# A change to a kernel

A Trainium2 kernel in raw Bass. Each change is traced through the code before it is run; then its result is given, and at the end why.

## The inputs

From the reference program:

~~~python
D_MODEL = 1024
BATCH = 1
SEQ = 256
DEPTH = 2
HEAD_DIM = 64
Q_BLOCK = 128
GLA_HEADS = 4
GLA_DK = 64
GLA_DV = 128
GLA_GATE_RANK = 16
GLA_GATE_TAU = 16.0
GLA_CHUNK = 64
DSA_HEADS = 8
IDX_HEADS = 8
IDX_DIM = 64
DSA_TOPK_MAX = 256
FOX_HEADS = 8
FORGET_BIAS_MEAN = 2.0
DIL_HEADS = 8
DIL_PATTERNS = ((128, 1), (512, 4), (2048, 16))
REL_BUCKETS = 32
REL_MAX_DIST = 2048
REL_HEADS = 8
D_FF = 2816
N_EXPERTS = 8
TOP_K = 2
D_FF_EXPERT = 3584
ALPHA = (2 * DEPTH) ** 0.25
BETA = (8 * DEPTH) ** -0.25
LN_EPS = 1e-5
AB_SPLITS = (GLA_HEADS * GLA_DK, GLA_HEADS * GLA_DK, GLA_HEADS * GLA_DV, GLA_HEADS * GLA_DV, GLA_GATE_RANK,
             DSA_HEADS * HEAD_DIM, DSA_HEADS * HEAD_DIM, DSA_HEADS * HEAD_DIM,
             IDX_HEADS * IDX_DIM, IDX_DIM, IDX_HEADS)
CD_SPLITS = (FOX_HEADS * HEAD_DIM, FOX_HEADS * HEAD_DIM, FOX_HEADS * HEAD_DIM, FOX_HEADS,
             DIL_HEADS * HEAD_DIM, DIL_HEADS * HEAD_DIM, DIL_HEADS * HEAD_DIM)
W_AB = sum(AB_SPLITS)
def setup_inputs(seed=0):
    out = dict(first_inputs(seed))
    for name, value in second_inputs(seed + 1).items():
        if name != "x":
            out[name + "_2"] = value
    return out
def setup_inputs(seed=0):
    import zlib
    import numpy as np
    out = dict(_drawn_inputs(seed))
    spreads = {}
    factors = {'b_gate_a': 4.054,
     'g_norm_a': 8.0,
     'b_forget': 33.664,
     'mix_norm_g_2': 5.167,
     'conv_b_2': 9.813,
     'conv_ln_g_2': 18.81,
     'conv_ln_b_2': 19.562,
     'ffn_norm_g_2': 3.972,
     'final_norm_g_2': 7.738}
    for name, (base, spread) in spreads.items():
        noise = np.random.default_rng([zlib.crc32(name.encode()), seed]).standard_normal(out[name].shape)
        drawn = base * np.exp(spread * noise) if base else spread * noise
        out[name] = jnp.asarray(drawn.astype(out[name].dtype))
    for name, factor in factors.items():
        out[name] = (out[name] * factor).astype(out[name].dtype)
    return out
~~~

## The kernel

This version passes the check below. Parts that the changes do not touch are left out, as marked.

~~~python
import concourse.bass as bass
from concourse import mybir
from contextlib import ExitStack
F32 = mybir.dt.float32
F32R = mybir.dt.float32r
I32 = mybir.dt.int32
U32 = mybir.dt.uint32
ALU = mybir.AluOpType
ACT = mybir.ActivationFunctionType
AX = mybir.AxisListType
P = 128
T = 256
TT = T // P
# ... lines 14 to 21 left out
NE = 8
# ... lines 23 to 32 left out
STEPS_ROUTER = 39
# ... lines 34 to 43 left out
def turn_unit(c):
    return up_unit(c + 1) if c < NCH_M - 1 else L_BODY - 5
# ... lines 46 to 55 stand in the diff
CD_VALUES = [3, 4, 5, 6, 7, 8, 9, 10, 13, 14, 15, 16, 18, 19, 20, 21]
CD_OUT_TURNED = [8, 14, 20, 22]
# ... lines 58 to 88 left out
B2_ORDER = [B2[n] + 256 * i for i in range(2) for n in ("a", "g")] + [B2[n] + 256 * i for i in range(2) for n in ("q", "k", "v")]
def build(nc, x_in, ln_g, ln_b, rel_table, w_in_ab, w_gate_a, b_gate_a, g_norm_a, w_out_ab, w_in_cd,
# ... lines 91 to 97 stand in the diff
            return ctx.enter_context(nc.sbuf_tensor(name, shape, dt))
        def sem(name):
            return ctx.enter_context(nc.semaphore(name))
# ... lines 101 to 111 left out
        ident = sb("ident", [P, P])
# ... lines 113 to 115 left out
        iota = sb("iota", [P, P])
# ... lines 117 to 148 left out
        small = sb("small", [P, 256])
        rstd_t = sb("rstd", [P, 8])
# ... lines 151 to 158 stand in the diff
        bank = [psum[:, i, :] for i in range(8)]
# ... lines 160 to 165 stand in the diff
        relrow = gA.rearrange("p h n -> p (h n)")[0:8, 0:3 * REL].rearrange("p (a n) -> p a n", a=3)
        gz = pr[:, 0, :].rearrange("p (t n) -> p t n", t=2)
# ... lines 168 to 188 left out
        mg = tk.rearrange("p c t -> p (c t)")[:, FM:2 * FM]
        upper_half = [wh[:, 0, :], wh[:, 1, :], wh3[:, :]]
# ... lines 191 to 201 stand in the diff
        rinv = small[:, 240:256]
        stat = small[:, 40:64]
        mv = small[:, 64:72]
        token = small[:, 72:74]
        top8 = small[:, 76:84]
        ms = small[:, 84:92]
# ... lines 208 to 214 stand in the diff
        rl = small[:, 164:180]
        topf = small[:, 180:188]
        trip_f = small[:, 190:192]
        lf = small[:, 192:208]
        flz = small[:, 208:224]
        fla = small[:, 224:240]
        best = rsum[:, 0:16]
        oh1 = rsum[:, 16:32]
        besti = rinv
# ... lines 224 to 233 left out
        filled = sem("fills_done")
# ... lines 235 to 246 left out
        step_done = sem("step_done")
        step_evac = sem("step_copied")
# ... lines 249 to 300 left out
        h_low = [sem("gated_lower_0"), sem("gated_lower_1")]
# ... lines 302 to 313 stand in the diff
        xe_ready = sem("gathered_copied")
        home_ready = sem("slot_homes_ready")
        ye_scaled = sem("expert_out_scaled")
        sums_begun = sem("residual_in_sbuf")
        sums_stored = sem("residual_in_dram")
# ... lines 319 to 326 stand in the diff
        rms_sq = sem("squares_ready")
# ... lines 328 to 336 left out
        v_chain = sem("vector_chain")
# ... lines 338 to 350 left out
        class Split:
# ... lines 352 to 355 left out
            def place(self):
# ... lines 357 to 368 left out
        def _(sp):
            at = [0]
            st = [0]
            def load(dst_of, src, j=0, rounds=0):
# ... lines 373 to 376 left out
                elif s_ == 1:
                    last = N0[1] - 1 - (N0[1] - 1 - i) % UNITS
                    sp.wait_ge(taken[0][i], trips * (L_BODY // UNITS) + (last // UNITS + 1))
# ... lines 380 to 433 left out
            trips = sp.value_load(trip_i[0:1, 0:1], min_val=NE, max_val=2 * NE)
# ... lines 435 to 448 left out
        def _(pe):
# ... lines 450 to 455 left out
            def first_of(ins):
                if freed:
                    ins.then_inc(freed.pop(), 1)
# ... lines 459 to 467 left out
            def keep_busy(n, b):
                for _ in range(n):
                    pe.matmul(bank[b].rearrange("p (a j) -> p a j", a=4), spin[:, :], spin[:, :].unsqueeze(1).broadcast_to([P, 4, P]),
                              start=True, stop=True)
# ... lines 472 to 477 left out
            def step_bank():
                j = steps[0]
                steps[0] += 1
                if j >= 2:
                    pe.wait_ge(step_evac, j - 1)
                return bank[6 + j % 2]
            def proj_transposed(middle=None):
# ... lines 485 to 494 left out
                last.then_inc(step_done, 1)
                split_done()
            def proj_natural(middle=None):
# ... lines 498 to 506 left out
                last.then_inc(step_done, 1)
                split_done()
            def narrow(part, c0, n):
# ... lines 510 to 514 left out
                last.then_inc(step_done, 1)
                pe.wait_ge(step_evac, steps[0])
# ... lines 517 to 519 left out
                last.then_inc(step_done, 1)
# ... lines 521 to 543 left out
            def group_scores(g, q, k, forget=False, masked=False):
                G, t, hp, n = step_of(g)
                if g % 4 == 0:
                    pe.wait_ge(step_evac, projected["k", G])
# ... lines 548 to 697 left out
            pe.wait_ge(filled, 4)
# ... lines 699 to 702 left out
            for i, w in enumerate((0, 0, 1)):
# ... lines 704 to 706 left out
                pe.matmul(ps[0:8, 0:REL], rel[:, w, :], onehot[:, i, :], start=True, stop=True).then_inc(step_done, 1)
# ... lines 708 to 711 left out
            for c0, n in ((0, 24), (24, P)):
# ... lines 713 to 716 left out
                last.then_inc(step_done, 1)
            pe.wait_ge(step_evac, steps[0] - 1)
# ... lines 719 to 721 left out
            last.then_inc(step_done, 1)
# ... lines 723 to 727 left out
            last.then_inc(step_done, 1)
            def index_scores(i):
                t, hp, n = i // 4, i % 4, P * (i // 4 + 1)
                if i == 0:
                    pe.wait_ge(step_evac, 8)
# ... lines 733 to 739 left out
            def gate_sums():
# ... lines 741 to 747 left out
                last.then_inc(step_done, 1)
# ... lines 749 to 767 left out
            def gla_outputs():
                pe.wait_ge(gla_Am, 4)
                pe.wait_ge(step_evac, 14)
# ... lines 771 to 810 left out
            pe.wait_ge(step_evac, steps[0])
# ... lines 812 to 836 left out
            for w in range(12):
# ... lines 838 to 846 left out
                if w == 2:
# ... lines 848 to 853 left out
                    last.then_inc(step_done, 1)
                    keep_busy(8, 0)
                    pe.wait_ge(step_evac, steps[0])
                    pe.wait_ge(late_in, 16)
            pe.wait_ge(step_evac, steps[0])
# ... lines 859 to 873 left out
            pe.matmul(ps[0:1, 16:24], ones[:, 0:1], chosen[:, 8:16], start=False, stop=True).then_inc(step_done, 1)
            def gather(n):
                pe.wait_ge(disp_ready, n)
                for k in range(KT):
                    for t in range(TT):
                        last = pe.matmul(bank[6 + k // 4][:, (k % 4) * P:(k % 4 + 1) * P], x[:, t, k * P:(k + 1) * P],
                                         disp[:, t, :], start=(t == 0), stop=(t == 1))
                        first_of(last)
                    if k % 4 == 3:
                        last.then_inc(xe_done, 1)
            def turn_rows(n):
                pe.wait_ge(xe_in, (n - 1) * 16)
                for k in range(KT):
                    last = pe.transpose(bank[6 + k // 4][:, (k % 4) * P:(k % 4 + 1) * P], xe[:, k * P:(k + 1) * P], ident[:, :])
# ... lines 888 to 912 stand in the diff
                u_, loads, i, n = halves.place()
# ... lines 914 to 936 left out
            def expert_down(c, e):
                for j in range(2):
# ... lines 939 to 941 left out
                    for kk in range(2):
                        f = 2 * j + kk
                        for n in range(2):
                            n_ = slice(n * 512, (n + 1) * 512)
                            last = thirds(bank[4 + n][:, :], (h_[:, kk, n_], l_[:, kk, n_]),
                                          (mTh[:, c % 2, f, :], mTl[:, c % 2, f, :]),
                                          c == 0 and f == 0, c == NCH_M - 1 and f == 3, turned=True)
                    if j == 1:
                        last.then_inc(m_down, 1)
# ... lines 951 to 956 stand in the diff
            assert halves.n == LENGTHS[0]
            assert not freed
            freed.append(unit_used)
            with pe.Fori(0, trips) as e:
                halves.at(0, LENGTHS[0], e * L_BODY, e * (L_BODY // UNITS))
                pe.wait_ge(xe_low, e * 2 + 2)
                for c in range(NCH_M):
                    expert_up(c, 0, 0, e)
# ... lines 965 to 979 stand in the diff
                expert_down(NCH_M - 2, e)
                expert_down(NCH_M - 1, e)
            first_of(pe.transpose(bank[0][:, 0:P], ident[:, :], ident[:, :]))
# ... lines 983 to 990 left out
            last.then_inc(step_done, 1)
# ... lines 992 to 1017 left out
            pe.wait_ge(step_evac, steps[0])
# ... lines 1019 to 1040 left out
        def _(act):
# ... lines 1042 to 1044 left out
            def link(ins):
                chain[0] += 1
                ins.then_inc(a_chain, 1)
                act.wait_ge(a_chain, chain[0])
# ... lines 1049 to 1051 left out
            def upper(after=None, count=0):
# ... lines 1053 to 1059 left out
                act.activation(upper_half[i], ring[:, u_, :], ACT.Copy).then_inc(hi_ready[s_], 1)
            def copy_transposed(gs=range(4)):
                for g in gs:
                    trs[0] += 1
                    act.wait_ge(tr_done, trs[0])
                    act.activation(xTh[:, 2 * g:2 * g + 2, :], bank[g].rearrange("p (k t) -> p k t", k=2),
                                   ACT.Copy).then_inc(tr_evac, 1)
            def step_out():
                j = steps[0]
                steps[0] += 1
                act.wait_ge(step_done, j + 1)
                return bank[6 + j % 2]
            def copy_step(dst, func=ACT.Copy, scale=1.0):
                act.activation(dst, step_out().rearrange("p (k t) -> p k t", k=2), func,
                               scale=scale).then_inc(step_evac, 1)
            def log_sigmoid_parts(ps, z, a):
                link(act.activation(z, ps, ACT.Copy))
                act.activation(a, z, ACT.Abs).then_inc(step_evac, 1)
                act.wait_ge(step_evac, steps[0])
# ... lines 1079 to 1091 left out
            def group_copy(g, of):
# ... lines 1093 to 1098 left out
                act.activation(dst, src, ACT.Copy).then_inc(a_pT, 1)
# ... lines 1100 to 1109 left out
            def trio_copy(g):
                act.wait_ge(a_tr, g + 1)
                act.wait_ge(a_pv, g - 1)
                act.activation(pT[:, g % 2, :], bank[2][:, :], ACT.Copy).then_inc(a_pT, 1)
            def out_upper(j, of, turned):
                act.wait_ge(o_turned, turned)
                dst = uTh[:, 2 * j:2 * j + 2, :] if j < 2 else xTh[:, 2 * j:2 * j + 2, :]
                act.activation(dst, of.rearrange("p (k t) -> p k t", k=2), ACT.Copy).then_inc(o_high, 1)
            def silus(s, c, before, shift=0):
# ... lines 1119 to 1121 left out
                for f in range(2):
# ... lines 1123 to 1125 left out
                    act.activation(hs[:, f, :], bank[f][:, T:2 * T], ACT.Copy).then_inc(one_copied[s], 1)
# ... lines 1127 to 1130 left out
                for f in range(2):
# ... lines 1132 to 1134 left out
                    act.activation(hn[:, f, :], bank[2 + f][:, T:2 * T], ACT.Copy).then_inc(up_copied[s], 1)
                upper()
                for f in range(2):
# ... lines 1138 to 1140 left out
                    act.activation(hTh[:, c % 2, f, :], hn[:, f, :], ACT.Copy).then_inc(h_high[s], 1)
            shift_half = [0]
            def deviations(n, of, spare):
                for t in range(TT):
# ... lines 1145 to 1148 left out
                    act.activation(spare[:, t, :], of[:, t, :], ACT.Square, bias=stat[:, c + 2:c + 3], scale=-1.0,
                                   accum_out=ms[:, t:t + 1]).then_inc(dev_ready, 1)
# ... lines 1151 to 1164 left out
            act.dma_start(ident[:, :], c_ident).then_inc(ident_in, 16)
            act.dma_start(rel[0:32, 0, :], rel_table).then_inc(rel_const, 16)
            act.dma_start(rel[0:32, 1, :], rel_bias_2).then_inc(rel_const, 16)
            act.dma_start(onehot[:, :, :], c_onehot).then_inc(rel_const, 16)
# ... lines 1169 to 1172 left out
            for i in range(3):
                act.activation(relrow[:, i, :], step_out()[0:8, 0:REL], ACT.Copy).then_inc(step_evac, 1)
            upper()
            act.wait_ge(small_in, 96)
            act.activation(wnh[:, :], wnraw, ACT.Copy).then_inc(narrow_hi, 1)
# ... lines 1178 to 1188 left out
            act.activation(nt[:, :], step_out()[0:24, 0:T], ACT.Copy).then_inc(step_evac, 1)
            act.activation(kiT[:, :], step_out()[:, 0:T], ACT.Copy).then_inc(step_evac, 1)
            act.activation(wi[:, :, :], step_out()[:, 0:48].rearrange("p (t n) -> p t n", t=2)[:, :, 16:24], ACT.Copy)\
               .then_inc(step_evac, 1)
# ... lines 1193 to 1235 left out
            for w in range(2, AB_UNITS):
# ... lines 1237 to 1254 left out
                if w == 3:
                    copy_step(gT[:, :, :], scale=1.0 / 16.0)
                    act.wait_ge(step_evac, steps[0])
# ... lines 1258 to 1272 left out
            act.activation(nt[0:8, :], step_out()[0:8, 0:T], ACT.Identity, bias=bforget[:, 0:1]).then_inc(step_evac, 1)
# ... lines 1274 to 1281 left out
            for w in range(12):
# ... lines 1283 to 1293 left out
                if w == 2:
                    act.activation(nfT, step_out()[0:8, 0:T], ACT.Copy, scale=-1.0).then_inc(step_evac, 1)
# ... lines 1296 to 1306 left out
            act.activation(nt[0:8, :], step_out()[0:8, 0:T], ACT.Copy).then_inc(step_evac, 1)
            act.activation(rl, step_out()[:, 0:16], ACT.Copy).then_inc(step_evac, 1)
            act.wait_ge(gate_ask, 1)
            act.activation(e2[:, 2:4], e2[:, 0:2], ACT.Exp).then_inc(gate_got, 1)
            ps = step_out()
            link(act.activation(slot, ps[:, 0:16], ACT.Copy))
            act.activation(counts[0:1, :], ps[0:1, 16:24], ACT.Copy).then_inc(step_evac, 1)
            def gathered(n):
                for i in range(2):
# ... lines 1316 to 1325 stand in the diff
            def expert_silu(c, e):
# ... lines 1327 to 1330 left out
            def expert_copy(c, e):
                act.wait_ge(m_tr, e * NCH_M + (c + 1))
                if c >= 2:
                    act.wait_ge(m_down, e * NCH_M + (c - 1))
# ... lines 1335 to 1346 stand in the diff
                upper(unit_used, e * L_BODY + 1)
                expert_out(e)
                for p in range(AHEAD, L_BODY + AHEAD - 1):
                    for c in range(NCH_M):
                        if p == SILU_AT[c]:
                            expert_silu(c, e)
                        if p == COPY_AT[c]:
# ... lines 1354 to 1361 stand in the diff
            halves.at(0, LENGTHS[0] + AHEAD - 1, trips * L_BODY, trips * (L_BODY // UNITS))
            upper(unit_used, trips * L_BODY + 1)
            halves.at(1, 0)
            def squares(waits):
                for t in range(TT):
                    for h_ in range(2):
                        s_ = slice(h_ * 512, (h_ + 1) * 512)
                        act.wait_ge(*waits[2 * t + h_])
                        act.activation(y[:, t, s_], x[:, t, s_], ACT.Square, scale=float(D) ** -0.5,
                                       accum_out=ms[:, 4 + 2 * t + h_:5 + 2 * t + h_]).then_inc(rms_sq, 1)
# ... lines 1372 to 1374 left out
            act.activation(cw[:, :, :], step_out()[:, 0:P].rearrange("p (c j) -> p c j", c=4), ACT.Copy)\
               .then_inc(step_evac, 1)
# ... lines 1377 to 1421 left out
        def _(dve):
            chain = [0]
            norms = [0]
            def link(ins):
                chain[0] += 1
                ins.then_inc(v_chain, 1)
                dve.wait_ge(v_chain, chain[0])
# ... lines 1429 to 1439 left out
            def lower_transposed(gs=range(4)):
                for g in gs:
# ... lines 1442 to 1444 left out
                    dve.tensor_tensor(xTl[:, k, :], bank[g].rearrange("p (k t) -> p k t", k=2),
                                      xTh[:, k, :].bitcast(F32), ALU.subtract).then_inc(tr_low, 1)
# ... lines 1447 to 1458 left out
            def residual(t, dst, alpha, done, n, totals):
# ... lines 1460 to 1463 left out
                if t == 1:
                    dve.nop().then_inc(sums_evac, 1)
# ... lines 1466 to 1469 left out
            def layer_norm(src, *sums):
# ... lines 1471 to 1484 left out
                def normed(t, h_):
                    s_ = slice(h_ * 512, (h_ + 1) * 512)
                    dve.scalar_tensor_tensor(x[:, t, s_], src[:, t, s_], rstd[:, t:t + 1], w[:, 1, s_],
                                             ALU.mult, ALU.add).then_inc(x_ready if t else x_half, 1)
# ... lines 1489 to 1508 left out
            def rms_norm(dst, n_sq, signals, *sums):
# ... lines 1510 to 1512 left out
                def scaled(t, h_):
                    s_ = slice(h_ * 512, (h_ + 1) * 512)
                    dve.scalar_tensor_tensor(dst[:, t, s_], x[:, t, s_], rstd[:, t:t + 1], w[:, s_],
                                             ALU.mult, ALU.mult).then_inc(signals[t], 1)
                if sums:
# ... lines 1518 to 1522 left out
                    dve.nop().then_inc(sums_evac, 1)
# ... lines 1524 to 1533 left out
            def group_add(g, add):
# ... lines 1535 to 1539 left out
                dve.tensor_reduce(negmax[:, 2 * (g % 2):2 * (g % 2) + 2], pairs(lg[:, g % 2, :], n),
                                  AX.X, ALU.max, negate=True).then_inc(a_max, 1)
            def group_normed(G, c0, of, used=None):
# ... lines 1543 to 1545 left out
                dve.tensor_tensor(u[:, :, c0:c0 + 256].rearrange("p t (h d) -> p t h d", h=4),
                                  of.rearrange("p (t h d) -> p t h d", t=2, h=4),
                                  r.rearrange("p (t h) -> p t h", t=2).unsqueeze(3).broadcast_to([P, TT, 4, HD]),
                                  ALU.mult).then_inc(a_done, 1)
            def trio_add(g):
# ... lines 1551 to 1561 left out
                dve.tensor_reduce(negmax[:, 4 * (g % 2):4 * (g % 2) + n], lg[:, g % 2, :].rearrange("p (h n) -> p h n", h=n),
                                  AX.X, ALU.max, negate=True).then_inc(a_max, 1)
            def out_lower(j, of, turned):
                dve.wait_ge(o_high, turned)
                k = slice(2 * j, 2 * j + 2)
                high, low = (uTh, uTl) if j < 2 else (xTh, xTl)
                dve.tensor_tensor(low[:, k, :], of.rearrange("p (k t) -> p k t", k=2),
                                  high[:, k, :].bitcast(F32), ALU.subtract).then_inc(o_low, 1)
            def relative():
                return lambda hp, lo: bias[:, 2 * hp:2 * hp + 2, lo:T]
            def gates(s, c, before, shift=0):
# ... lines 1573 to 1575 left out
                for f in range(2):
                    dve.wait_ge(one_copied[s], ft + f + 1 + shift)
                    dve.tensor_tensor(hs[:, f, :], hs[:, f, :], bank[f][:, 0:T], ALU.add).then_inc(up_added[s], 1)
                lower()
                for f in range(2):
                    dve.wait_ge(up_copied[s], ft + f + 1 + shift)
                    dve.tensor_tensor(hn[:, f, :], hn[:, f, :], bank[2 + f][:, 0:T], ALU.add).then_inc(gate_sum[s], 1)
                for f in range(2):
                    dve.wait_ge(gate_sum[s], ft + f + 1 + shift)
                    dve.wait_ge(silu_done[s], ft + f + 1 + shift)
                    dve.tensor_tensor(hn[:, f, :], hn[:, f, :], hs[:, f, :], ALU.mult).then_inc(gated[s], 1)
# ... lines 1587 to 1602 left out
                    halves.skip()
            dve.memset(rel[32:33, :, :], 1.0)
# ... lines 1605 to 1611 stand in the diff
            lower_transposed()
            for _ in range(2):
                lower()
            dve.wait_ge(narrow_hi, 1)
            dve.tensor_tensor(wnl[:, :], wnraw, wnh[:, :].bitcast(F32), ALU.subtract).then_inc(narrow_lo, 1)
# ... lines 1617 to 1619 left out
            def index_sum(i):
# ... lines 1621 to 1630 left out
                dve.nop().then_inc(idx_acc, 1)
# ... lines 1632 to 1641 left out
            def gla_operands():
                dve.wait_ge(gla_exp, 4)
                dve.wait_ge(step_evac, 12)
# ... lines 1645 to 1651 left out
            def gla_masked():
                dve.wait_ge(rel_out, 48)
                for h in range(4):
                    dve.wait_ge(gla_A, h + 1)
                    dve.tensor_tensor(gA[:, h, 0:T], bank[h][:, 0:T], cum[:, 0, :], ALU.mult)
                    dve.tensor_tensor(gA[:, h, T:384], bank[h][:, T:384], cum[:, 1, P:T], ALU.mult).then_inc(gla_Am, 1)
            def gla_weighted(i):
                dve.wait_ge(step_evac, 18 + i)
# ... lines 1660 to 1675 left out
            def ab_gap(i):
                if i == 4:
                    dve.wait_ge(step_evac, 12)
# ... lines 1679 to 1751 left out
            dve.wait_ge(step_evac, STEPS_ROUTER)
            tiles = [slice(8 * t, 8 * t + 8) for t in range(TT)]
            def both(step):
                for t, s8 in enumerate(tiles):
                    last = step(t, s8)
                link(last)
            both(lambda t, s8: dve.max(best[:, s8], rl[:, s8]))
            both(lambda t, s8: dve.max_index(topi[:, s8], best[:, s8], rl[:, s8]))
            dve.tensor_tensor(e2[:, 0:2], best[:, 1:16:8], best[:, 0:16:8], ALU.subtract).then_inc(gate_ask, 1)
            link(dve.tensor_copy(besti, topi[:, :]))
            both(lambda t, s8: dve.tensor_scalar(oh1[:, s8], iota[:, 0:8], besti[:, 8 * t:8 * t + 1], None, ALU.is_equal))
            both(lambda t, s8: dve.tensor_scalar(oh2[:, s8], iota[:, 0:8], besti[:, 8 * t + 1:8 * t + 2], None, ALU.is_equal))
            dve.tensor_tensor(chosen, oh1, oh2, ALU.add).then_inc(route_ready, 1)
            dve.wait_ge(gate_got, 1)
# ... lines 1766 to 1791 stand in the diff
                    k = slice(4 * i, 4 * i + 4)
                    dve.tensor_tensor(xTl[:, k, 0:P], bank[6 + i].rearrange("p (k t) -> p k t", k=4),
                                      xTh[:, k, 0:P].bitcast(F32), ALU.subtract).then_inc(xe_low, 1)
            def expert_gate(c, e):
                dve.wait_ge(m_silu, e * NCH_M + (c + 1))
                dve.wait_ge(m_two, e * NCH_M + (c + 1))
# ... lines 1798 to 1815 stand in the diff
            trips = dve.value_load(trip_i[0:1, 0:1], min_val=NE, max_val=2 * NE)
            def scatter_last(t):
                dve.wait_ge(sums_back, 32)
                for n in range(2):
                    dve.wait_ge(sc_done, 2 * t + n + 1)
                    s_ = u[:, t, n * 512:(n + 1) * 512]
                    last = dve.scalar_tensor_tensor(s_, s_, 1.0, bank[(6, 2)[t] + n][:, :], ALU.mult, ALU.add,
# ... lines 1823 to 1825 left out
            def expert_low(c, e):
                dve.wait_ge(m_high, e * NCH_M + (c + 1))
                dve.tensor_tensor(mTl[:, c % 2, :, :], bank[2 + c % 2].rearrange("p (f t) -> p f t", f=4),
                                  mTh[:, c % 2, :, :].bitcast(F32), ALU.subtract).then_inc(m_low, 1)
            assert halves.n == LENGTHS[0] + AHEAD - 1
            with dve.Fori(0, trips) as e:
                halves.at(0, LENGTHS[0] + AHEAD - 1, e * L_BODY, e * (L_BODY // UNITS))
                lower()
                for p in range(AHEAD, L_BODY + AHEAD - 1):
                    for c in range(NCH_M):
                        if p == GATE_AT[c]:
                            expert_gate(c, e)
                        if p == COPY_AT[c]:
# ... lines 1839 to 1855 stand in the diff
            rms_norm(u, 0, (x_half, x_ready))
            dve.memset(upad[:, 0:4, 0:CONV - 1], 0.0)
            lower_transposed()
            halves.at(0, LENGTHS[0] + AHEAD - 1, trips * L_BODY, trips * (L_BODY // UNITS))
# ... lines 1860 to 1862 left out
            def glu():
                dve.wait_ge(step_evac, STEPS_GLU)
                dve.tensor_tensor(upad[:, 0:2, CONV - 1:], ta[:, 0:2, :], tb[:, 0:2, :], ALU.mult).then_inc(conv_in, 1)
# ... lines 1866 to 1881 left out
            def b2_gap(i):
# ... lines 1883 to 1895 left out
                if i == 14:
                    assert all(n > m for n, m in zip(tapped[FIRST_TILE:], CONV_MOVED[FIRST_TILE:]))
                    dve.nop().then_inc(conv_moved, 1)
# ... lines 1899 to 1911 left out
            dve.nop().then_inc(conv_done, 1)
# ... lines 1913 to 1921 left out
            for t in range(TT):
# ... lines 1923 to 1925 left out
                dve.scalar_tensor_tensor(nr[:, t, :], nr[:, t, :], rstd[:, t:t + 1], convb,
                                         ALU.mult, ALU.add).then_inc(conv_n, 1)
# ... lines 1928 to 1938 left out
        def _(pool):
            def weights(n, rows):
# ... lines 1941 to 1964 left out
            def link(ins):
                chain[0] += 1
                ins.then_inc(g_chain, 1)
                pool.wait_ge(g_chain, chain[0])
            chain = [0]
            asked = [0]
            for i in range(3):
                pool.wait_ge(step_evac, 1 + i)
                pool.dma_start(rel_rows[i], relrow[:, i, :]).then_inc(rel_out, 16)
            pool.wait_ge(rel_out, 48)
            for i in range(3):
                pool.wait_ge(step_evac, 12 + 2 * i)
                pool.dma_start(rel_dram[i], rel_rows[i].unsqueeze(0).broadcast_to([P, H, REL])).then_inc(rel_spread[i], 16)
# ... lines 1978 to 1983 stand in the diff
            bias_table(1)
            lower(0, 18)
            rstd_tiles()
            weights(1, (ln_g[0, 1:2, :], ln_b[0, 1:2, :]))
            pool.dma_start(rowsel[:, :, :], c_rowsel).then_inc(late_in, 16)
            lower(0, 18 + 3 * NCH_D)
            rstd_tiles()
            weights(2, (ln_g[1, 0:1, :], ln_b[1, 0:1, :]))
# ... lines 1992 to 1999 left out
            weights(3, (ln_g[1, 1:2, :], ln_b[1, 1:2, :]))
            pool.dma_start(mixg, mix_norm_g_2.broadcast_to([P, D])).then_inc(ln_in, 16)
            lower(0, LENGTHS[0])
            pool.dma_start(token, c_token).then_inc(token_in, 16)
            pool.dma_start(sum_rows[T:T + P, :], x[:, 0, :]).then_inc(outs_added, 16)
            for t in range(TT):
                pool.dma_start(x_rows[t * P:(t + 1) * P, :], x[:, t, :]).then_inc(x_saved, 16)
# ... lines 2007 to 2024 stand in the diff
            pool.wait_ge(outs_added, trips * 16 + 16)
            pool.nop().then_inc(pool_saw, 1)
# ... lines 2027 to 2030 left out
            weights(5, (ffn_norm_g_2,))
            pool.wait_ge(conv_in, 1)
            pool.wait_ge(step_evac, STEPS_GLU + 2)
            pool.tensor_tensor(upad[:, 2:4, CONV - 1:], ta[:, 2:4, :], tb[:, 2:4, :], ALU.mult).then_inc(conv_in, 1)
# ... lines 2035 to 2041 left out
def constants():
# ... lines 2043 to 2051 left out
    times = (dist <= 128).astype(int) + (dist % 4 == 0) + (dist % 16 == 0)
    past = dist >= 0
    plain = np.where(past, 0.0, NEG)
    dilated = np.where(past & (times > 0), np.log(np.maximum(times, 1)), NEG)
    rowadd = np.stack([plain, dilated, plain])[None].astype(np.float32)
    onehot = np.ascontiguousarray(np.concatenate([onehot, rowadd], 0))
    rowsel = np.zeros((8, 8, P), np.float32)
# ... lines 2059 to 2064 stand in the diff
        "c_causal": np.where(t[None, :] <= q[:, None], 0.0, NEG).astype(np.float32),
        "c_iota": np.broadcast_to(np.arange(P, dtype=np.float32), (P, P)).copy(),
# ... lines 2067 to 2072 stand in the diff
       "mix_norm_g_2", "w_in_2", "rel_bias_2", "conv_w_2", "conv_b_2", "conv_ln_g_2", "conv_ln_b_2", "w_out_2",
       "ffn_norm_g_2", "w_gate_2", "w_up_2", "w_down_2", "final_norm_g_2"]
def kernel(**inputs):
    import numpy as np
# ... lines 2077 to 2087 left out
~~~

## The check

Each version is built for the chip and then run in the instruction-level simulator with its race detector on. The run must end, and the outputs must be finite and agree with the reference within bounds. A version can fail by a data race, a semaphore race, a deadlock, NaN or inf, wrong values, a read of memory that it has not written, or a refusal by the build. The simulator fills memory that was never written with NaN and refuses most reads of bytes that still belong to an earlier tile.

## Change 1, to the kernel above

~~~diff
--- before.py
+++ after.py
@@ -46,10 +46,7 @@
 SILU_AT = [up_unit(c) + 1 + AHEAD for c in range(NCH_M)]
 GATE_AT = [up_unit(c) + 3 + AHEAD for c in range(NCH_M)]
 COPY_AT = [turn_unit(c) + AHEAD + (c < NCH_M - 1) for c in range(NCH_M)]
-TURNED_AT = 13
-DISPATCH_AT = 20
 GATHERED_AT = up_unit(NCH_M - 1) + 4 + AHEAD
-ROWS_AT = 27
 HOMES_AT = 16
 CD_SCORES = [0, 1, 2, 3, 4, 5, 6, 7, 10, 11, 12, 13, 16, 17, 18, 19]
 CD_TURNED = [2, 3, 4, 5, 6, 7, 8, 9, 12, 13, 14, 15, 17, 18, 19, 20]
@@ -91,7 +88,7 @@
           b_forget, w_out_cd, w1_dense, w3_dense, w2_dense, w_router, w1_moe, w3_moe, w2_moe,
           mix_norm_g_2, w_in_2, rel_bias_2, conv_w_2, conv_b_2, conv_ln_g_2, conv_ln_b_2, w_out_2,
           ffn_norm_g_2, w_gate_2, w_up_2, w_down_2, final_norm_g_2,
-          c_ident, c_cum, c_causal, c_iota, c_onehot, c_rowsel, c_token, out):
+          c_ident, c_cum, c_causal, c_iota, c_onehot, c_rowsel, c_token, c_slots, out):
     ctx = ExitStack()
     with ctx:
         def sb(name, shape, dt=F32):
@@ -151,8 +148,12 @@
         topi = sb("topi", [P, 16], U32)
         trip_i = sb("trip_i", [1, 1], I32)
         half = sb("half", [P, 8])
-        table = sb("table", [P, 2 * NE + 1, 6])
-        cur = sb("cur", [P, 6])
+        cur = sb("cur", [P, 4])
+        row_at = sb("row_at", [P, 4], I32)
+        entry = sb("entry", [P, 4, 3], I32)
+        entry_at = sb("entry_at", [P, 1], I32)
+        slots = sb("slots", [P, 3], I32)
+        places = sb("places", [P, 48])
         slotg = sb("slotg", [P, 1])
         spin = sb("spin", [P, P], F32R)
         psum = ctx.enter_context(nc.psum_tensor("psum", [P, 8, 512], F32))
@@ -160,6 +161,7 @@
         rel_rows = nc.dram_tensor("rel_rows", (3, H, REL), F32, kind="Internal").ap()
         rel_dram = nc.dram_tensor("rel_scratch", (3, P, H, REL), F32, kind="Internal").ap()
         x_rows = nc.dram_tensor("x_rows", (T, D), F32, kind="Internal").ap()
+        slot_rows = nc.dram_tensor("slot_rows", ((2 * NE + 1) * P, 3), I32, kind="Internal").ap()
         sum_rows = nc.dram_tensor("sum_rows", (T + P, D), F32, kind="Internal").ap()
         uf = u.rearrange("p t d -> p (t d)")
         onehot = uf[0:33, 0:3 * REL].rearrange("p (a n) -> p a n", a=3)
@@ -191,11 +193,13 @@
         lower_half = [wl[:, 0, :], wl[:, 1, :], wl3[:, :]]
         disp = nv[:, 0, 0:T].rearrange("p (t j) -> p t j", t=TT)
         dispT = nv[:, 1, 0:T]
-        token_of = topi[:, 0:1]
+        token_of = slots[:, 0:1]
         home = topi[:, 8:9]
         ye = y[:, 0, :]
-        spare_row = small[:, 74:75]
-        from_spare = small[:, 188:190]
+        home_f = small[:, 74:76]
+        position = places[:, 32:36]
+        place = places[:, 36:40]
+        past = places[:, 40:44]
         xe = ta.rearrange("p c t -> p (c t)")
         negmax = small[:, 0:8]
         rsum = small[:, 8:40]
@@ -208,7 +212,6 @@
         e2 = small[:, 92:100]
         rstd8 = rstd_t[:, 0:8]
         rstd = rstd_t[:, 0:2]
-        comb = small[:, 100:116]
         chosen = small[:, 116:132]
         slot = small[:, 132:148]
         oh2 = small[:, 148:164]
@@ -302,12 +305,13 @@
         down_done = [sem("down_done_0"), sem("down_done_1")]
         route_ready = sem("routes_ready")
         trip_ready = sem("trip_ready")
-        cur_ready = sem("expert_columns_ready")
         disp_ready = sem("dispatch_ready")
         x_saved = sem("tokens_in_dram")
         token_in = sem("token_numbers_in")
-        rows_done = sem("slot_tokens_summed")
-        rows_ready = sem("slot_tokens_ready")
+        slots_begun = sem("slot_table_filled")
+        entries_ready = sem("slot_entries_ready")
+        entries_out = sem("slot_entries_in_dram")
+        slots_in = sem("slots_in")
         pool_saw = sem("pool_waits_passed")
         xe_in = sem("expert_rows_in")
         xe_done = sem("gathered")
@@ -319,8 +323,7 @@
         outs_added = sem("expert_out_added_in_dram")
         sums_back = sem("expert_sums_in_sbuf")
         sc_done = sem("scattered")
-        pt_done = sem("dispatch_transposed")
-        pt_ready = sem("dispatch_copied")
+        last_ready = sem("last_slots_matrix_ready")
         moe_done = sem("moe_done")
         conv_moved = sem("conv_sums_in_sbuf")
         conv_turned = sem("conv_transposed")
@@ -888,25 +891,10 @@
                     first_of(last)
                     if k % 4 == 3:
                         last.then_inc(xe_done, 1)
-            def slot_rows(n):
-                pe.wait_ge(disp_ready, n)
-                for t in range(TT):
-                    last = pe.matmul(bank[7][:, 2:3], disp[:, t, :], token[:, t:t + 1], start=(t == 0), stop=(t == 1))
-                    first_of(last)
-                last.then_inc(rows_done, 1)
-            def turn_dispatch(n):
-                for t in range(TT):
-                    first_of(pe.transpose(bank[6][:, t * P:(t + 1) * P], disp[:, t, :], ident[:, :]))
-                for t in range(TT):
-                    last = pe.matmul(bank[7][:, 0:1], disp[:, t, :], cur[:, 4 + t:5 + t], start=(t == 0), stop=(t == 1))
-                for t in range(TT):
-                    last = pe.matmul(bank[7][:, 4:5], disp[:, t, :], from_spare[:, t:t + 1], start=(t == 0), stop=(t == 1))
-                last.then_inc(pt_done, 1)
-            keep_busy(11, 5)
+            keep_busy(4, 5)
             pe.wait_ge(step_evac, steps[0])
             gather(1)
             keep_busy(5, 5)
-            pe.wait_ge(token_in, 16)
             pe.wait_ge(trip_ready, 1)
             trips = pe.value_load(trip_i[0:1, 0:1], min_val=NE, max_val=2 * NE)
             def unit(form):
@@ -951,6 +939,7 @@
                     freed.append(unit_used)
             def scatter(t, b):
                 for h_ in range(2):
+                    pe.wait_ge(last_ready, t + 1)
                     pe.wait_ge(ye_scaled, trips * 2 + (h_ + 1))
                     first_of(pe.matmul(bank[b + h_][:, :], dispT[:, t * P:(t + 1) * P], ye[:, h_ * 512:(h_ + 1) * 512],
                                        start=True, stop=True).then_inc(sc_done, 1))
@@ -965,15 +954,10 @@
                     if c > 0:
                         expert_turn(c - 1, e)
                     expert_up(c, 0, 1, e)
-                    if c == 2:
-                        turn_dispatch(e + 1)
-                    if c == 4:
-                        slot_rows(e + 2)
                     expert_up(c, 1, 0, e)
                     expert_up(c, 1, 1, e)
                     if 1 < c < NCH_M - 1:
                         expert_down(c - 2, e)
-                pe.wait_ge(pt_ready, e + 1)
                 turn_rows(e + 2)
                 expert_down(NCH_M - 3, e)
                 expert_turn(NCH_M - 1, e)
@@ -1316,10 +1300,6 @@
                     act.wait_ge(xe_done, n * 2 + (i - 1))
                     act.activation(xTh[:, 4 * i:4 * i + 4, 0:P], bank[6 + i].rearrange("p (k t) -> p k t", k=4),
                                    ACT.Copy).then_inc(xe_ready, 1)
-            def turned(n):
-                act.wait_ge(pt_done, n)
-                act.activation(dispT[:, :], bank[6][:, 0:T], ACT.Copy)
-                act.activation(slotg[:, :], bank[7][:, 0:1], ACT.Copy).then_inc(pt_ready, 1)
             gathered(1)
             act.wait_ge(trip_ready, 1)
             trips = act.value_load(trip_i[0:1, 0:1], min_val=NE, max_val=2 * NE)
@@ -1335,12 +1315,13 @@
                 act.activation(mTh[:, c % 2, :, :], bank[2 + c % 2].rearrange("p (f t) -> p f t", f=4),
                                ACT.Copy).then_inc(m_high, 1)
             def expert_out(n):
+                act.wait_ge(home_ready, n + 1)
                 act.wait_ge(outs_added, n * 16 + 16)
                 for h_ in range(2):
                     act.activation(ye[:, h_ * 512:(h_ + 1) * 512], bank[4 + h_][:, :], ACT.Copy, scale=slotg[:, 0:1])\
                        .then_inc(ye_scaled, 1)
             assert halves.n == LENGTHS[0] + AHEAD - 1
-            act.wait_ge(filled, 5)
+            act.wait_ge(filled, 4)
             with act.Fori(0, trips) as e:
                 halves.at(0, LENGTHS[0] + AHEAD - 1, e * L_BODY, e * (L_BODY // UNITS))
                 act.activation(flz[:, 0:1], flz[:, 0:1], ACT.Silu)
@@ -1354,8 +1335,6 @@
                             expert_copy(c, e)
                     if p == GATHERED_AT:
                         gathered(e + 2)
-                    if p == TURNED_AT:
-                        turned(e + 1)
                     upper(unit_used, e * L_BODY + (p - AHEAD + 2))
             act.wait_ge(unit_used, trips * L_BODY + 1)
             expert_out(trips)
@@ -1605,7 +1584,7 @@
             dve.memset(ones[:, :], 1.0).then_inc(filled, 1)
             dve.memset(spin[:, :].bitcast(F32), 1.0).then_inc(filled, 1)
             dve.memset(half[:, :], -0.5).then_inc(filled, 1)
-            dve.memset(table[:, :, :], 0.0).then_inc(filled, 1)
+            dve.memset(slotg[:, :], 0.0).then_inc(filled, 1)
             def log_sigmoid(z, a, dst, n):
                 dve.wait_ge(ls_a, n)
                 dve.scalar_tensor_tensor(dst, z, 0.0, a, ALU.min, ALU.subtract).then_inc(ls_b, 1)
@@ -1766,26 +1745,34 @@
             link(dve.tensor_scalar(ms[:, 0:2], e2[:, 2:4], 1.0, None, ALU.add))
             link(dve.reciprocal(ms[:, 2:4], ms[:, 0:2]))
             link(dve.tensor_tensor(ms[:, 4:6], e2[:, 2:4], ms[:, 2:4], ALU.mult))
-            both(lambda t, s8: dve.tensor_scalar(comb[:, s8], oh1[:, s8], ms[:, 2 + t:3 + t], None, ALU.mult))
-            both(lambda t, s8: dve.scalar_tensor_tensor(comb[:, s8], oh2[:, s8], ms[:, 4 + t:5 + t], comb[:, s8],
-                                                        ALU.mult, ALU.add))
-            for r in range(2):
-                e_ = slice(r * 8, r * 8 + 8)
-                both(lambda t, s8: dve.tensor_copy(table[:, e_, 2 + t], chosen[:, s8]))
-                both(lambda t, s8: dve.tensor_copy(table[:, e_, 4 + t], comb[:, s8]))
-            dve.wait_ge(step_evac, STEPS_ROUTER + 1)
-            for r in range(2):
-                both(lambda t, s8: dve.tensor_scalar(table[:, r * 8:r * 8 + 8, t], slot[:, s8], -1.0 - P * r, None, ALU.add))
-            def dispatch(e):
-                dve.tensor_copy(cur[:, :], table[:, bass.ds(e, 1), :].rearrange("p a n -> p (a n)")).then_inc(cur_ready, 1)
-                dve.wait_ge(cur_ready, e + 1)
-                dve.scalar_tensor_tensor(from_spare, token, -float(T), cur[:, 0:2], ALU.add, ALU.subtract)
-                for t in range(TT):
-                    last = dve.tensor_scalar(disp[:, t, :], iota[:, :], cur[:, t:t + 1], cur[:, 2 + t:3 + t],
-                                             ALU.is_equal, ALU.mult)
-                last.then_inc(disp_ready, 1)
+            dve.tensor_copy(cur[:, 2:4], chosen[:, 0:16:8])
+            dve.wait_ge(step_done, STEPS_ROUTER + 1)
+            link(dve.tensor_scalar(cur[:, 0:2], bank[6 + STEPS_ROUTER % 2][:, 0:16:8], -1.0, None, ALU.add))
+            for t in range(TT):
+                last = dve.tensor_scalar(disp[:, t, :], iota[:, :], cur[:, t:t + 1], cur[:, 2 + t:3 + t],
+                                         ALU.is_equal, ALU.mult)
+            last.then_inc(disp_ready, 1)
+            def slot_entries():
+                picked = places[:, 0:32].rearrange("p (a e) -> p a e", e=8)
+                weights = entry.bitcast(F32)
+                dve.wait_ge(token_in, 16)
+                dve.tensor_tensor(places[:, 0:16], oh1, slot, ALU.mult)
+                link(dve.tensor_tensor(places[:, 16:32], oh2, slot, ALU.mult))
+                link(dve.tensor_reduce(position, picked, AX.X, ALU.add))
+                dve.tensor_scalar(past, position, P + 0.5, float((NE - 1) * P), ALU.is_gt, ALU.mult)
+                link(dve.scalar_tensor_tensor(place, besti.rearrange("p (t e) -> p e t", t=TT)[:, 0:2, :], float(P), position,
+                                              ALU.mult, ALU.add))
+                dve.scalar_tensor_tensor(row_at[:, :], place, -1.0, past, ALU.add, ALU.add)
+                for r in range(2):
+                    for f in range(2):
+                        dve.tensor_copy(entry[:, 2 * r:2 * r + 2, f], token)
+                dve.tensor_copy(entry_at[:, :], token[:, 0:1])
+                dve.tensor_scalar(home, token[:, 0:1], float(T), None, ALU.add).then_inc(home_ready, 1)
+                dve.tensor_copy(weights[:, :, 2], ms[:, 2:6]).then_inc(entries_ready, 1)
             def homes(n):
-                dve.tensor_tensor(home, bank[7][:, 4:5], spare_row, ALU.add).then_inc(home_ready, 1)
+                dve.tensor_copy(slotg[:, :], slots[:, 2:3].bitcast(F32))
+                dve.tensor_scalar(entry_at[:, :], entry_at[:, :], float(P), None, ALU.add)
+                dve.tensor_copy(home, slots[:, 1:2]).then_inc(home_ready, 1)
             def lower_gathered(n):
                 for i in range(2):
                     dve.wait_ge(xe_ready, n * 2 + (i - 1))
@@ -1798,18 +1785,13 @@
                 if c >= 1:
                     dve.wait_ge(m_tr, e * NCH_M + c)
                 dve.tensor_tensor(mg, mh, bank[1][:, :], ALU.mult).then_inc(m_gate, 1)
-            dve.wait_ge(token_in, 16)
-            dispatch(0)
+            dve.wait_ge(step_evac, STEPS_ROUTER + 1)
             link(dve.tensor_reduce(trip_f[0:1, 0:1], counts[0:1, :], AX.X, ALU.max))
             link(dve.tensor_scalar(trip_f[0:1, 1:2], trip_f[0:1, 0:1], P + 0.5, float(NE), ALU.is_gt, ALU.mult))
             dve.tensor_scalar(trip_i[:, :], trip_f[0:1, 1:2], float(NE), None, ALU.add).then_inc(trip_ready, 1)
-            dve.tensor_scalar(dispT[:, :], disp.rearrange("p t j -> p (t j)"), 0.0, None, ALU.mult)
-            link(dve.tensor_scalar(spare_row, token[:, 0:1], float(T), None, ALU.add))
-            dve.tensor_copy(home, spare_row).then_inc(home_ready, 1)
-            dve.memset(slotg[:, :], 0.0).then_inc(filled, 1)
-            dve.wait_ge(filled, 5)
             lower()
             lower_gathered(1)
+            slot_entries()
             for t in range(TT):
                 dve.tensor_scalar(u[:, t, :], x[:, t, :], ALPHA, None, ALU.mult).then_inc(sums_begun, 1)
             dve.wait_ge(trip_ready, 1)
@@ -1839,17 +1821,17 @@
                             expert_low(c, e)
                     if p == HOMES_AT:
                         dve.wait_ge(outs_added, e * 16 + 32)
-                        dve.wait_ge(pt_done, e + 1)
+                        dve.wait_ge(slots_in, e * 16 + 16)
                         homes(e)
-                    if p == DISPATCH_AT:
-                        dve.wait_ge(pt_done, e + 1)
-                        dispatch(e + 1)
-                    if p == ROWS_AT:
-                        dve.wait_ge(rows_done, e + 1)
-                        dve.tensor_copy(token_of[:, :], bank[7][:, 2:3]).then_inc(rows_ready, 1)
                     if p == GATHERED_AT:
                         lower_gathered(e + 2)
                     lower()
+            dve.wait_ge(home_ready, trips + 1)
+            link(dve.tensor_copy(home_f[:, 0:1], home))
+            link(dve.tensor_scalar(home_f[:, 1:2], home_f[:, 0:1], -float(P), None, ALU.add))
+            for t in range(TT):
+                dve.tensor_scalar(dispT[:, t * P:(t + 1) * P], iota[:, :], home_f[:, t:t + 1], None, ALU.is_equal)\
+                   .then_inc(last_ready, 1)
             for t in range(TT):
                 scatter_last(t)
             layer_norm(u)
@@ -1978,6 +1960,8 @@
                 if i == 0:
                     bias_table(0)
             weights(0, (ln_g[0, 0:1, :], ln_b[0, 0:1, :]))
+            by_expert = "(e p) c -> e (p c)"
+            pool.dma_start(slot_rows.rearrange(by_expert, p=P), c_slots.rearrange(by_expert, p=P)).then_inc(slots_begun, 16)
             pool.wait_ge(filled, 4)
             rstd_of(8)
             pool.wait_ge(a_done, 2)
@@ -2007,18 +1991,30 @@
             pool.wait_ge(trip_ready, 1)
             trips = pool.value_load(trip_i[0:1, 0:1], min_val=NE, max_val=2 * NE)
             pool.wait_ge(x_saved, 32)
+            def next_slots():
+                pool.indirect_dma_start(out=slots[:, :], out_offset=None, in_=slot_rows,
+                                        in_offset=bass.IndirectOffsetOnAxis(ap=entry_at[:, 0:1], axis=0)).then_inc(slots_in, 16)
             for t in range(TT):
                 pool.wait_ge(sums_begun, t + 1)
                 pool.dma_start(sum_rows[t * P:(t + 1) * P, :], u[:, t, :]).then_inc(sums_stored, 16)
             pool.wait_ge(sums_stored, 32)
+            pool.wait_ge(slots_begun, 16)
+            pool.wait_ge(entries_ready, 1)
+            for a in range(4):
+                pool.indirect_dma_start(out=slot_rows, out_offset=bass.IndirectOffsetOnAxis(ap=row_at[:, a:a + 1], axis=0),
+                                        in_=entry[:, a, :], in_offset=None).then_inc(entries_out, 16)
+            pool.wait_ge(entries_out, 64)
+            next_slots()
             with pool.Fori(0, trips) as e:
-                pool.wait_ge(home_ready, e + 1)
                 pool.wait_ge(outs_added, e * 16 + 16)
                 pool.wait_ge(ye_scaled, e * 2 + 2)
                 pool.nop().then_inc(pool_saw, 1)
                 pool.indirect_dma_start(out=sum_rows, out_offset=bass.IndirectOffsetOnAxis(ap=home, axis=0),
                                         in_=ye, in_offset=None, compute_op=ALU.add).then_inc(outs_added, 16)
-                pool.wait_ge(rows_ready, e + 1)
+                pool.wait_ge(home_ready, e + 2)
+                pool.nop().then_inc(pool_saw, 1)
+                next_slots()
+                pool.wait_ge(slots_in, e * 16 + 32)
                 pool.nop().then_inc(pool_saw, 1)
                 pool.indirect_dma_start(out=xe, out_offset=None, in_=x_rows,
                                         in_offset=bass.IndirectOffsetOnAxis(ap=token_of[:, 0:1], axis=0)).then_inc(xe_in, 16)
@@ -2059,6 +2055,7 @@
     for h in range(8):
         rowsel[h, h] = 1
     q = P + np.arange(P)
+    own = np.arange((2 * NE + 1) * P) % P
     return {
         "c_ident": np.eye(P, dtype=np.float32),
         "c_cum": np.ascontiguousarray(cum),
@@ -2067,6 +2064,7 @@
         "c_onehot": onehot,
         "c_rowsel": rowsel,
         "c_token": np.ascontiguousarray(t.astype(np.float32).reshape(TT, P).T),
+        "c_slots": np.stack([0 * own, T + own, 0 * own], 1).astype(np.int32),
     }
 INS = ["x", "ln_g", "ln_b", "rel_table", "w_in_ab", "w_gate_a", "b_gate_a", "g_norm_a", "w_out_ab", "w_in_cd",
        "b_forget", "w_out_cd", "w1_dense", "w3_dense", "w2_dense", "w_router", "w1_moe", "w3_moe", "w2_moe",
~~~

### Trace

1. Hunks in order.
 - Constants: TURNED_AT, DISPATCH_AT, ROWS_AT removed. `c_slots` added.
 - Buffers: `table` removed, `cur` is 4 wide; `row_at`, `entry`, `entry_at`, `slots`, `places` are new, and DRAM `slot_rows` has 17·128 rows of 3 int32. `token_of` moves to `slots[:, 0:1]`; `home_f` takes `small[:, 74:76]`.
 - Semaphores: cur_ready, rows_*, pt_* removed; slots_begun, entries_ready, entries_out, slots_in, last_ready added.
 - PE: `slot_rows`, `turn_dispatch` and the pt_ready and token_in waits go; `scatter` waits last_ready.
 - ACT: `turned` goes; `expert_out` waits home_ready; `filled` 5 becomes 4.
 - DVE: direct expert-0 dispatch, `slot_entries`, new `homes`, final dispT.
 - Pool: table fill, four scatters, `next_slots`.

2. Space: `table` frees 408 B and `cur` 8 B per partition; the new tensors take 16 + 48 + 4 + 12 + 192 = 272 B. Use falls. `home_f` covers the old `spare_row` at 74 and column 75, between `token` (72:74) and `top8` (76:84).

3. Does `filled` still reach 4? The `table` memset becomes a slotg memset with the same increment, and the later slotg memset (the fifth) goes with its waits. Counts agree.

4. Early dispatch: DVE waits `step_done >= STEPS_ROUTER + 1` (40) and reads `bank[6 + 39 % 2]`, bank 7, columns 0 and 8, the slots of expert 0 in both token tiles. ACT takes the same step and reads bank 7 too, unordered with DVE. The Trainium skill's PSUM page counts read against read in one bank and quadrant as a collision on silicon. Does the check see it? The removed code had the same pattern: ACT's `turned` read `bank[7][:, 0:1]` and DVE's `homes` read `bank[7][:, 4:5]`, both after pt_done with nothing between them, and that version passes. So unordered reads alone do not fail this check, though the exposure on hardware is real.

5. Can PE overwrite bank 7 under the DVE read? `gather(1)` waits step_evac for ACT and `disp_ready` 1 for DVE; disp_ready follows the linked read. The first of the two `cur` writes precedes the linked one on the in-order engine, so the scalar reads have both.

6. Values of the entries. `picked` has four groups: oh1·slot for tiles 0 and 1, then oh2·slot for both, so `position` is (rank, tile). `besti.rearrange("p (t e) -> p e t")[:, 0:2, :]` is also (rank, tile). Row = 128·e + position − 1 + past. For position 128, past is 0 and the row is 128e+127; for 129 past is 896 and the row is 128(e+8). Rows are unique over tokens and choices. `ms[:, 2:6]` holds the first-choice weights of tiles 0 and 1, then the second-choice weights: same order. The token columns repeat for both ranks. `link` covers both products, `position` and `place`; `past` precedes the linked `place` on the same queue.

7. Operand legality: `place` is [P,4] while the besti view is [P,2,2], each of four elements per partition. The strided view does not flatten. Whether the builder demands equal shapes is not shown; the same holds for `entry.bitcast(F32)` on a tensor rather than on a slice. Both remain small risks. Float to int32 outputs carry values below 2^24.

8. Table set-up on Pool: fill increments slots_begun by 16, waited before the scatters; `entries_ready` covers row_at, entry and entry_at, all earlier on DVE. Four scatters follow with no wait among them, sharing entries_out, then `wait_ge(entries_out, 64)`. Rows differ, so no bytes overlap by step 6; the total 64 is reached only when all four have landed. A detector that treated each scatter as writing the whole tensor would complain; nothing printed says it does.

9. Trip 0: `next_slots` uses entry_at = p, rows 0..127, slots_in 16. ACT's expert_out(0) needs home_ready 1 (from slot_entries) and scales by slotg 0. Pool scatters to home 256+p after ye_scaled 2; outs_added becomes 32. DVE at p = 16 waits outs_added 32 and slots_in 16, then homes(0): slotg and home for expert 0, entry_at + 128, home_ready 2. Pool waits home_ready 2, fetches expert 1, waits slots_in 32, gathers xe, xe_in 16, which `turn_rows(2)` awaits. Expert 0's rows came from `gather(1)`. No cycle.

10. Did removing Pool's home_ready wait at the loop top leave home unordered? ye_scaled 2e+2 comes from ACT after `act.wait_ge(home_ready, n + 1)`, with n = e, so the order is carried. Overwriting home and slotg in homes(e) needs outs_added 16e+32, after the scatter and ACT's read.

11. Middle trip e = 3: could `next_slots` overwrite `slots` while the previous xe gather reads its indices? It waits home_ready 5, made by homes(3), after DVE's `lower_gathered(4)` in trip 2, which needed xe_ready, xe_done and xe_in 48. The gather had finished. The same chain shows PE had finished reading xe before it is refilled. entry_at is rewritten only after slots_in for the fetch that used it.

12. Banks 6 and 7: with pt_ready gone, `turn_rows(e+2)` follows `pe.wait_ge(xe_low, e * 2 + 2)` at the top of the trip, so DVE and hence ACT have read the previous contents. The removed `first_of` callers only passed a pending `freed`; the neighbouring expert calls follow directly as for other c.

13. Last trip: with trips = 16 the final fetch reads rows 2048..2175 of 2176. With trips 8 it reads rows 1024..1151, filled defaults (token 0, weight 0). homes(trips−1) makes home_ready trips+1, meeting both the ACT and DVE waits. dispT is one where home − 128t equals the column; spare homes ≥ 256 match neither. PE's two last_ready waits follow each dispT write. Bank 6 is free because lower_gathered(trips+1) precedes last_ready on DVE.

14. Initial contents: c_slots is (0, T+own, 0), so unfilled slots have weight 0 and home on spare rows. Scatter-add indices within one trip are unique: distinct tokens, distinct spares. The wrapper that declares `c_slots` as int32 is left out.

15. Weighing: no certain fault was met. The riskiest new accesses are the four unordered scatters, closed by distinct `row_at` values and `wait_ge(entries_out, 64)`, and the rewriting of `slots`, closed by `home_ready` e + 2. What remains is builder strictness on shapes and the detector's grain on indirect writes. The forecast is a pass.

Verdict before the run: it passes the check (chance of passing: 75 in 100).

### Result

The version failed with a data race.

~~~text
PsumBankConflict: PSUM bank conflict (core 0): Activation READ(psum) and the earlier DVE READ(psum) both use PSUM bank 7, partitions 0-31, and nothing orders them: the earlier instruction is DVE instruction #376 and engine Activation is only synchronized with DVE instructions through #371.
Prior Instruction I-7756 : DVE TensorScalarPtr wait:S[step_done]>=40 out=[dt.float32@cur_set:[[4, 128], [1, 2]]] in=[dt.float32@psum_set+3584:[[4096, 128], [8, 2]], -1] op0=AluOpType.add reverse0=False op1=AluOpType.bypass reverse1=False apply_transpose=False is_tensor_scalar_addr=False is_scalar_tensor_tensor=False is_tensor_tensor_scan=False negate_second_output=False  update:S[vector_chain]++1
Current Instruction I-6335 : ACT Activation wait:S[step_done]>=40 out=[dt.float32@small_set+132:[[256, 128], [1, 16]]] in=[dt.float32@psum_set+3584:[[4096, 128], [1, 16]], 0, 1, 0] func=ActivationFunctionType.Copy  update:S[scalar_chain]++1
~~~

## Trying a fix

Step 4 found it: DVE #376, waiting `step_done >= 40`, and the Activation copy into `slot` both read bank 7, with Activation synchronized only through #371. A repair must order them or take one of the two reads off bank 7. Reading `slot` after `step_evac` reaches `STEPS_ROUTER + 1` does so, without delaying ACT.

~~~diff
--- before.py
+++ after.py
@@ -1747,6 +1747,6 @@
             link(dve.tensor_tensor(ms[:, 4:6], e2[:, 2:4], ms[:, 2:4], ALU.mult))
             dve.tensor_copy(cur[:, 2:4], chosen[:, 0:16:8])
-            dve.wait_ge(step_done, STEPS_ROUTER + 1)
-            link(dve.tensor_scalar(cur[:, 0:2], bank[6 + STEPS_ROUTER % 2][:, 0:16:8], -1.0, None, ALU.add))
+            dve.wait_ge(step_evac, STEPS_ROUTER + 1)
+            link(dve.tensor_scalar(cur[:, 0:2], slot[:, 0:16:8], -1.0, None, ALU.add))
             for t in range(TT):
                 last = dve.tensor_scalar(disp[:, t, :], iota[:, :], cur[:, t:t + 1], cur[:, 2 + t:3 + t],
~~~

ACT links its copy into `slot` before the `counts` copy raises `step_evac`, so count 40 makes `slot` complete, and DVE no longer touches bank 7 here. ACT needs nothing from DVE between `gate_ask` and that increment, so no cycle arises. No space or count changes. The remaining risk is a hidden fault later, mainly the four unordered scatters into `slot_rows` if the detector takes an indirect write as the whole tensor. Chance of passing: 77 in 100.

The patched version passed the check.

The run confirms that with `slot` as source the reported conflict is gone and no other fault shows; the patched version was not run on a chip. It cures the fault and gives up only the direct bank read and its overlap with ACT's copies. The forecast's "ACT needs nothing from DVE between `gate_ask` and that increment" is false: DVE adds `chosen` after `gate_ask`, and PE's matmul for that step reads it. This precedes DVE's wait, so no cycle.

## Why change 1 failed

The rule that decides the case comes from the message: the reads of one PSUM bank by two engines on the same 32-partition quadrant must be ordered, even though neither writes. A shared wait on the producing matmul does not order them, since one increment frees both.

Before the change DVE waited `step_evac, STEPS_ROUTER + 1` and read the SBUF copy `slot`, so ACT alone read the bank.

A chip is exposed too: the Trainium skill's PSUM page measured ScalarE read against VectorE read in one bank and quadrant as PSUM_COLLISION, status 1004, mostly with wrong data. This kernel on a chip: not run.

The trace in hindsight. Step 4 went wrong. It named the exact pair, "unordered with DVE", and the page's rule, then dismissed both because ACT's `turned` and DVE's `homes` had read bank 7 "with nothing between them" in the passing kernel.

That premise was not checked. `turned` ran at TURNED_AT = 13 and `homes` at HOMES_AT = 16. ACT issued `upper(...)`, which increments `hi_ready`, at the end of each pass, so after `turned` in pass 13, and DVE called `lower()` at the end of passes 13 to 15, before `homes`. That handshake likely ordered the two reads; the body of `lower` is left out. So the old pair did not show that the checker ignores reads.

Step 15's "no certain fault was met" rests on that dismissal and is false with it. The doubts about shapes in step 7 and about four unordered scatters in steps 8 and 15 name lines that the patched version keeps, and it passed.

To carry over. When a change lets a second engine read a PSUM bank, for instance directly instead of from the SBUF copy, check that some semaphore orders the two engines' reads wherever they share a 32-partition quadrant, since a shared wait on the producer does not. Before taking an older pair as proof that such reads are allowed, trace the handshakes between its two places in the loop.
